# A change to a kernel

A Trainium2 kernel in raw Bass for eight cores. Each change is traced through the code before it is run; then its result is given, and at the end why.

## The inputs

From the reference program:

~~~python
D_MODEL = 1024
BATCH = 16
SEQ = 2048
DEPTH = 2
N_A_LAYERS = DEPTH // 2
N_B_LAYERS = DEPTH - N_A_LAYERS
LRU_WIDTH = 1344
LRU_BLOCKS = 8
LRU_BLOCK_DIM = LRU_WIDTH // LRU_BLOCKS
LRU_CONV_WIDTH = 4
RG_C = 8.0
N_HEADS = 16
N_KV_HEADS = 2
HEAD_DIM = 64
GROUP = N_HEADS // N_KV_HEADS
ROPE_DIM = HEAD_DIM // 4
ROPE_THETA = 500000.0
WINDOW = 128
BLOCK = 128
D_FF = 3 * D_MODEL
FFN_CONV_WIDTH = 3
EPS = 1e-6
MAX_POS_OFFSET = 4096
MASK_VALUE = -1e30
def setup_inputs(seed: int = 0) -> dict:
    key = jax.random.key(seed)
    ks = jax.random.split(key, 32)
    f32 = jnp.float32
    def nrm(k, shape, fan_in):
        return jax.random.normal(k, shape, f32) * (fan_in ** -0.5)
    def gain(k, shape):
        return 1.0 + 0.05 * jax.random.normal(k, shape, f32)
    def bias(k, shape):
        return 0.02 * jax.random.normal(k, shape, f32)
    x = jax.random.normal(ks[0], (BATCH, SEQ, D_MODEL), f32)
    offsets = jax.random.randint(ks[1], (BATCH, 1), 0, MAX_POS_OFFSET, dtype=jnp.int32)
    positions = (offsets + jnp.arange(SEQ, dtype=jnp.int32)[None, :]).astype(jnp.int32)
    u = jax.random.uniform(ks[2], (N_A_LAYERS, LRU_WIDTH), f32, minval=0.9, maxval=0.999)
    s_a = u ** (1.0 / RG_C)
    lam = jnp.log(s_a) - jnp.log1p(-s_a)
    qkv_w = N_HEADS * HEAD_DIM
    kv_w = N_KV_HEADS * HEAD_DIM
    return {
        "x": x,
        "positions": positions,
        "a_norm": gain(ks[3], (N_A_LAYERS, D_MODEL)),
        "a_w_gate": nrm(ks[4], (N_A_LAYERS, D_MODEL, LRU_WIDTH), D_MODEL),
        "a_w_in": nrm(ks[5], (N_A_LAYERS, D_MODEL, LRU_WIDTH), D_MODEL),
        "a_conv_w": nrm(ks[6], (N_A_LAYERS, LRU_CONV_WIDTH, LRU_WIDTH), LRU_CONV_WIDTH),
        "a_conv_b": bias(ks[7], (N_A_LAYERS, LRU_WIDTH)),
        "a_w_rg": nrm(ks[8], (N_A_LAYERS, LRU_BLOCKS, LRU_BLOCK_DIM, LRU_BLOCK_DIM), LRU_BLOCK_DIM),
        "a_b_rg": bias(ks[9], (N_A_LAYERS, LRU_WIDTH)),
        "a_w_ig": nrm(ks[10], (N_A_LAYERS, LRU_BLOCKS, LRU_BLOCK_DIM, LRU_BLOCK_DIM), LRU_BLOCK_DIM),
        "a_b_ig": bias(ks[11], (N_A_LAYERS, LRU_WIDTH)),
        "a_lam": lam,
        "a_w_out": nrm(ks[12], (N_A_LAYERS, LRU_WIDTH, D_MODEL), LRU_WIDTH),
        "kv_norm": gain(ks[13], (D_MODEL,)),
        "w_k": nrm(ks[14], (D_MODEL, kv_w), D_MODEL),
        "w_v": nrm(ks[15], (D_MODEL, kv_w), D_MODEL),
        "k_norm": gain(ks[16], (HEAD_DIM,)),
        "b_norm": gain(ks[17], (N_B_LAYERS, D_MODEL)),
        "b_w_q": nrm(ks[18], (N_B_LAYERS, D_MODEL, qkv_w), D_MODEL),
        "q_norm": gain(ks[19], (N_B_LAYERS, HEAD_DIM)),
        "sinks": 0.5 * jax.random.normal(ks[20], (N_B_LAYERS, N_HEADS), f32),
        "b_w_o": nrm(ks[21], (N_B_LAYERS, qkv_w, D_MODEL), qkv_w),
        "f_norm": gain(ks[22], (DEPTH, D_MODEL)),
        "f_w_up": nrm(ks[23], (DEPTH, D_MODEL, 2 * D_FF), D_MODEL),
        "f_conv_w": nrm(ks[24], (DEPTH, FFN_CONV_WIDTH, 2 * D_FF), FFN_CONV_WIDTH),
        "f_conv_b": bias(ks[25], (DEPTH, 2 * D_FF)),
        "f_w_down": nrm(ks[26], (DEPTH, D_FF, D_MODEL), D_FF),
    }
~~~

## The kernel

This version passes the check below. Parts that the changes do not touch are left out, as marked.

~~~python
import numpy as np
import concourse.bass as bass
import concourse.mybir as mybir
from contextlib import ExitStack
from concourse.bass_utils import run_bass_kernel_spmd
F32 = mybir.dt.float32
BF16 = mybir.dt.bfloat16
I32 = mybir.dt.int32
AF = mybir.ActivationFunctionType
ALU = mybir.AluOpType
NCORES = 8
D = 1024
S = 2048
NSEQ = 2
T = 512
NT = S // T
NB = T // 128
KD = D // 128
LW = 1344
LWP = 1408
NJ = LWP // 128
LBLK = 168
FF = 3072
NPAIR = FF // 128
NH = 16
HD = 64
NCH = KD + 1
EPS = 1e-6
ROPE_DIM = 16
NF = ROPE_DIM // 2
NPC = 128 // NF
ROPE_THETA = 500000.0
TWO_PI = float(2 * np.pi)
NG = 4
NW = 5
TAB_EXP = "natural_log_exp_and_others"
TAB_GELU = "gelu_apprx_tanh_and_others"
def gate_tile_list():
    tiles = []
    for j in range(NJ):
        c0, c1 = j * 128, min(j * 128 + 128, LW)
        b0, b1 = c0 // LBLK, (c1 - 1) // LBLK
        r0, r1 = b0 * LBLK, (b1 + 1) * LBLK
        tiles.append(list(range(r0 // 128, (r1 - 1) // 128 + 1)))
    return tiles
GT = gate_tile_list()
NGT = sum(len(g) for g in GT)
RI_AT = [2 * 128 * 128 * sum(len(g) for g in GT[:j]) for j in range(NJ + 1)]
def attn_jobs(t):
    jobs = []
    for i in range(NB):
        nb = t * NB + i
        kbs = [kb for kb in (nb - 1, nb) if kb >= 0]
        for g in range(2):
            for hg in range(2):
                for n, kb in enumerate(kbs):
                    jobs.append((i, g, hg, n, kb, len(kbs)))
    return jobs
WROWS = {"w_in": 704, "w_gate": 704, "w_ri": 2 * NGT * 8, "w_out": 704, "w_up0": 3072, "w_down0": 1536,
         "w_k": 64, "w_v": 64, "w_q": 512, "w_o": 512, "w_up1": 3072, "w_down1": 1536}
NSTAGE = 3
def light_tiles(u):
    if u[0] == "rin":
        return [("w_in", u[3] * 128 * 1024, 1024)]
    if u[0] == "rgate":
        return [("w_gate", u[3] * 128 * 1024, 1024), ("w_ri", RI_AT[u[3]], 256 * len(GT[u[3]]))]
    if u[0] == "rout":
        return [("w_out", u[3] * 128 * NJ * 128, NJ * 128)]
    if u[0] == "proj":
        return [("w_k", 0, 1024)] if u[3] == 0 else [("w_q", (u[3] - 1) * 128 * 1024, 1024)]
    if u[0] == "vproj":
        return [("w_v", 0, 1024)]
    if u[0] == "oproj":
        return [("w_o", u[3] * 128 * 1024, 1024)]
    return []
# ... lines 76 to 100 left out
def head_of(light, s, t):
    squares = [("lsq", s, t, light, KD - 1)] if light == "a" else [("lsq", s, t, light, None)]
    norm = [("lnorm", s, t, light)]
    products = [("kxn", s, t), ("lxn", s, t, light)] if light == "a" else [("lxn", s, t, light)]
    return squares, norm, products
def r_plan(s, t):
    plan = {k: [] for k in range(-1, 33)}
    plan[-1] = ([("rhalo", s, t)] if t else []) + [("rin", s, t, j) for j in range(7)]
    g0, g1, g2 = (0, 1, 2, 3), (4, 5, 6, 7), (8, 9, 10)
    plan[0] = [("rin", s, t, 7)]
    plan[1] = [("rin", s, t, 8)]
    for i in range(4):
        plan[2 + i] = [("rgate", s, t, i)]
    plan[6] = [("rexp", s, t, g0)]
    plan[7] = [("rin", s, t, 9), ("rsqrt", s, t, g0[:2])]
    plan[8] = [("rsqrt", s, t, g0[2:]), ("rscan", s, t, 0), ("rin", s, t, 10)]
    plan[9] = [("rscan", s, t, 1)]
    plan[10] = [("rscan", s, t, 2), ("rgate", s, t, 4)]
    plan[11] = [("rscan", s, t, 3), ("rgate", s, t, 5)]
    plan[12] = [("rgate", s, t, 6)]
    plan[13] = [("rgate", s, t, 7)]
    plan[14] = [("rexp", s, t, g1)]
    plan[15] = [("rsqrt", s, t, g1[:2])]
    plan[16] = [("rsqrt", s, t, g1[2:]), ("rscan", s, t, 4)]
    plan[17] = [("rscan", s, t, 5)]
    plan[18] = [("rscan", s, t, 6), ("rgate", s, t, 8)]
    plan[19] = [("rscan", s, t, 7), ("rgate", s, t, 9)]
    plan[20] = [("rgate", s, t, 10)]
    plan[21] = [("rexp", s, t, g2)]
    plan[22] = [("rsqrt", s, t, g2[:2])]
    plan[23] = [("rsqrt", s, t, g2[2:]), ("rscan", s, t, 8)]
    plan[24] = [("rscan", s, t, 9)]
    plan[25] = [("rscan", s, t, 10)]
    plan[28] = [("rout", s, t, 0)]
    plan[29] = [("rout", s, t, 1)]
    plan[30] = [("rout", s, t, 2)]
    plan[32] = [("rout", s, t, m) for m in range(3, KD)]
    return plan
def a_plan(s, t):
    plan = {k: [] for k in range(-1, 33)}
    def chain(n):
        return ([("proj", s, t, n)] if n < NCH else []) + ([("ms", s, t, n - 1)] if 0 <= n - 1 < NCH else []) + (
            [("rot", s, t, n - 2)] if 0 <= n - 2 < NCH else [])
    plan[-1] = [("rope", s, t)] + chain(0) + [("vproj", s, t)] + chain(1)
    for i in range(9):
        plan[i] = chain(2 + i)
    jobs = jobs_in_twos(t)
    steps = [NPAIR - 1] + [k / 2 for k in range(2 * NPAIR, 2 * 32)]
    values = []
    for at, two in zip(steps, jobs):
# ... lines 151 to 153 left out
    plan[steps[len(jobs)]] = plan.get(steps[len(jobs)], []) + values + sums_of(values, t)
    plan[32] += [("oproj", s, t, m) for m in range(KD)]
    return plan
def jobs_in_twos(t):
    n = len(attn_jobs(t))
    return [(jn, jn + 1) for jn in range(0, n, 2)]
def sums_of(values, t):
    jobs = attn_jobs(t)
    return [("normo",) + u[1:] for u in values if jobs[u[3]][3] == jobs[u[3]][5] - 1]
def merge(a, b):
    out = []
    ia = ib = 0
    while ia < len(a) or ib < len(b):
        if ib >= len(b) or (ia < len(a) and (ia + 1) * len(b) <= (ib + 1) * len(a)):
            out.append(a[ia])
            ia += 1
        else:
            out.append(b[ib])
            ib += 1
    return out
def schedule():
    order = [("xload", 0, 0)] + [("x", 0, 0, blk) for blk in range(NB)] + [("xload", 1, 0)]
    order += [("lsq", 0, 0, "r", None), ("lnorm", 0, 0, "r"), ("lxn", 0, 0, "r")]
    n_slots = 4 * NT * 2 // 2 + 1
    for k in range(n_slots):
        light = ("r" if (k // 2) % 2 == 0 else "a", k % 2, k // 4) if k < n_slots - 1 else None
        ffn = ((k + 1) % 2, ((k - 1) // 2) % 2, (k - 1) // 4) if k >= 1 else None
        plan = {i: [] for i in range(-1, 33)}
# ... lines 182 to 186 left out
        if ffn:
            s, l, t = ffn
            if light and light[0] == "r":
                at_norm, at_xn = 2 + (light[2] > 0), 4 + (light[2] > 0)
            else:
                at_norm, at_xn = (4, 5) if light else (0, 0)
            lead.insert(min(at_xn, len(lead)), ("fxn", s, l, t))
            lead.insert(min(at_norm, len(lead)), ("fnorm", s, l, t))
            if t:
# ... lines 196 to 262 left out
def build_program():
    nc = bass.Bass("TRN2", target_bir_lowering=False, dynamic_dma_scratch_size=1024)
    es = ExitStack()
    order = schedule()
    def dram_in(name, shape, dt=F32):
        return nc.dram_tensor(name, list(shape), dt, kind="ExternalInput").ap()
    def dram_tmp(name, shape, dt):
        return nc.dram_tensor(name, list(shape), dt, kind="Internal").ap()
    x_d = dram_in("x", [NSEQ, S, D])
    pos_d = dram_in("pos", [NSEQ, S], I32)
    y_d = nc.dram_tensor("y", [NSEQ, S, D], F32, kind="ExternalOutput").ap()
# ... lines 274 to 285 left out
    ARENA = 57040 * 4
    arena_t = es.enter_context(nc.sbuf_tensor("arena", [128, ARENA // 4], F32))
    base = nc.sbuf_base - ARENA
    place = {"at": base}
    def buf(name, shape, dtype):
        size = int(np.prod(shape)) * (4 if dtype in (F32, I32) else 2)
        tensor = nc.alloc_sbuf_tensor_at(name, [128] + list(shape), dtype, offset=place["at"])
        place["at"] += (size + 31) // 32 * 32
        assert place["at"] <= base + ARENA, name
        return tensor[:]
# ... lines 296 to 299 left out
    gains = buf("gains_s", [5, KD], F32)
# ... lines 301 to 321 left out
    f_xn = buf("fxn", [KD, T], BF16)
    f_rstd = buf("frstd", [T], F32)
    at = place["at"]
    f_sq = buf("fsq", [KD, T], BF16)
    PC = NSEQ * S // NPC
# ... lines 327 to 335 left out
    at = place["at"]
# ... lines 337 to 340 left out
    l_xn = buf("lxn", [KD, T], BF16)
    l_rstd = buf("lrstd", [T], F32)
# ... lines 343 to 349 left out
    ra_at = place["at"]
# ... lines 351 to 355 left out
    end = place["at"]
# ... lines 357 to 359 left out
    rec_s = [buf(f"rec{i}", [256], F32) for i in range(2)]
    assert place["at"] <= two
    place["at"] = one
    xnk = buf("xnk", [KD, T], BF16)
    assert place["at"] == ra_at
    l_sq = buf("lsq", [KD, T], BF16)
    place["at"] = two
    attT = buf("attT", [KD, T], BF16)
# ... lines 368 to 370 left out
    stage = [buf(f"stage{i}", [2048], F32) for i in range(NSTAGE - 1)]
# ... lines 372 to 374 left out
    place["at"] = one
    cmatf = buf("cmatf", [3, 128], F32)
    place["at"] = end
    psum_t = es.enter_context(nc.psum_tensor("psum", [128, 8 * 512], F32))
    ps = [psum_t[:, b * 512:(b + 1) * 512] for b in range(8)]
    def semaphore(name):
        return es.enter_context(nc.semaphore(name))
    bank_full = [semaphore(f"bank_full{b}") for b in range(8)]
    bank_free = [semaphore(f"bank_free{b}") for b in range(8)]
    const_in = semaphore("const_in")
    cmat_in = semaphore("cmat_in")
    cmat_set = semaphore("cmat_set")
    cst_set = semaphore("cst_set")
    rder_step = semaphore("rder_step")
    rder_act = semaphore("rder_act")
    sk_set = semaphore("sk_set")
    skb_set = semaphore("skb_set")
    stage_in = [semaphore(f"stage_in{i}") for i in range(NSTAGE)]
    w_cast = semaphore("w_cast")
    lw_out = [semaphore(f"lw_out{i}") for i in range(NW)]
    wup_out = [semaphore(f"wup_out{i}") for i in range(3)]
    wd_out = [semaphore(f"wd_out{i}") for i in range(2)]
    xin_in = [semaphore(f"xin_in{i}") for i in range(NB)]
    yo_out = [semaphore(f"yo_out{i}") for i in range(2)]
    lsq_full = semaphore("lsq_full")
    fsq_full = semaphore("fsq_full")
    lrstd_full = semaphore("lrstd_full")
    frstd_full = semaphore("frstd_full")
    lxn_full = semaphore("lxn_full")
    kxn_full = semaphore("kxn_full")
    fxn_full = semaphore("fxn_full")
    rstd_ln = semaphore("rstd_ln")
    lw_in = [semaphore(f"lw_in{i}") for i in range(NW)]
    acc_full = semaphore("acc_full")
    rtail_full = semaphore("rtail_full")
    rhalo_step = semaphore("rhalo_step")
    conv_step = semaphore("conv_step")
    xr_full = semaphore("xr_full")
    tuh_full = semaphore("tuh_full")
    a_full = semaphore("a_full")
    a2_full = semaphore("a2_full")
    sqrt_ln = semaphore("sqrt_ln")
    sqrt_full = semaphore("sqrt_full")
    u_full = semaphore("u_full")
    y_full = semaphore("y_full")
    state_full = semaphore("state_full")
    ob_full = semaphore("ob_full")
    wup_in = [semaphore(f"wup_in{i}") for i in range(3)]
    wd_in = [semaphore(f"wd_in{i}") for i in range(2)]
    facc_full = semaphore("facc_full")
    ftail_full = semaphore("ftail_full")
    fhalo_step = semaphore("fhalo_step")
    tap_full = semaphore("tap_full")
    halo_full = semaphore("halo_full")
    gelu_full = semaphore("gelu_full")
    actb_full = semaphore("actb_full")
    posi_in = semaphore("posi_in")
    rope_step = semaphore("rope_step")
    sin_full = semaphore("sin_full")
    rope_out = semaphore("rope_out")
    rope_set = semaphore("rope_set")
    rope_in = semaphore("rope_in")
    qsq_full = semaphore("qsq_full")
    rq_ln = semaphore("rq_ln")
    rq_full = semaphore("rq_full")
    head_step = semaphore("head_step")
    rot_full = semaphore("rot_full")
    prob_full = semaphore("prob_full")
    mask_full = semaphore("mask_full")
    pt_free = semaphore("pt_free")
    rec_ln = semaphore("rec_ln")
    rec_full = semaphore("rec_full")
    def cw(j, i):
        return recc[:, j, i:i + 1]
    N_CONST = 7
    nth, kinds = {}, {}
    for u in order:
        nth[u] = kinds.get(u[0], 0)
# ... lines 453 to 464 left out
        elif u[0] in ("lnorm", "fnorm"):
# ... lines 466 to 471 left out
    def before(kind, u):
        i = where[u]
        while i > 0:
            i -= 1
            if order[i][0] == kind:
                return order[i]
        return None
    where = {u: i for i, u in enumerate(order)}
    lw_list, lw_no = [], {}
    for u in order:
        for i, (n, first, cols) in enumerate(light_tiles(u)):
# ... lines 483 to 487 left out
    def lay_out(ring_tiles, ring, size, halves):
        n_load, n_store, cast = [0] * size, [0] * size, [None] * size
        for n, key in enumerate(ring_tiles):
            if (key[0], 0) in wc_no if halves == 2 else key in wc_no:
                n_store[n % size] += halves
                cast[n % size] = src_cast[(ring, n)] = wc_no[(key[0], 1) if halves == 2 else key]
            else:
                n_load[n % size] += 1
            loads_of[(ring, n)], stores_of[(ring, n)] = n_load[n % size], n_store[n % size]
            last_cast[(ring, n)] = cast[n % size]
    lay_out([t[:2] for t in lw_list], "light", NW, 1)
    lay_out([(u, 0) for u in order if u[0] == "up"], "up", 3, 1)
    lay_out([(u, 0) for u in order if u[0] == "down"], "down", 2, 2)
    def tile_of(u):
        _, ring, v, i = u
        if ring == "light":
            n = lw_no[(v, i)]
            _, _, name, first, cols = lw_list[n]
            return ring, n, lw[n % NW][:, 0:cols], lw_out[n % NW], name, first, cols, 0, cols
        n = nth[v]
        _, _, l, _, c = v
        if ring == "up":
            return ring, n, wup_s[n % 3].rearrange("p a g b -> p (a g b)"), wup_out[n % 3], f"w_up{l}", c * 128 * 2048, 2048, 0, 2048
        half = NPAIR * 64
        return (ring, n, wd_s[n % 2].rearrange("p a b -> p (a b)")[:, i * half:(i + 1) * half], wd_out[n % 2], f"w_down{l}",
                c * 128 * NPAIR * 128, NPAIR * 128, i * half, half)
    def user_before(ring, n):
        if ring == "light":
            if n < NW:
                return None
            old, oi = lw_list[n - NW][:2]
            return old + ("gate" if oi == 0 else "ig",) if old[0] == "rgate" else old
        if ring == "up":
            return up_order[n - 3] + (1,) if n >= 3 else None
        return down_order[n - 2] if n >= 2 else None
    bank_of = {}
    bank_uses = [0] * 8
    def tensor_program(pe):
        pe.wait_ge(const_in, 16 * N_CONST)
        pe.wait_ge(cmat_set, 1)
        ring = {"n": 0}
        def take(b, key):
            n = bank_uses[b]
            bank_uses[b] = n + 1
            bank_of[key] = (b, n + 1)
            if n > 0:
                pe.wait_ge(bank_free[b], n)
            return ps[b]
        def light_bank():
            ring["n"] += 1
            return 4 + (ring["n"] - 1) % 4
        def light_weight(u, i):
            n = lw_no[(u, i)]
            if ("light", n) in src_cast:
                pe.wait_ge(w_cast, src_cast[("light", n)] + 1)
            else:
                pe.wait_ge(lw_in[n % NW], 16 * loads_of[("light", n)])
            return lw[n % NW].rearrange("p (a b) -> p a b", b=128)
        for u in order:
# ... lines 547 to 573 left out
            elif kind == "lnorm":
# ... lines 575 to 577 left out
                for k in range(KD):
                    pe.wait_ge(lsq_full, lsq_no[(s, t, lk, k)])
                    i = pe.matmul(bk, ones_bf, l_sq[:, k, :], start=k == 0, stop=k == KD - 1)
                i.then_inc(bank_full[b])
# ... lines 582 to 588 left out
            elif kind == "rin":
# ... lines 590 to 592 left out
                bk = take(b, u)
                for k in range(KD):
                    if j == 0:
                        pe.wait_ge(lxn_full, KD * nth[("lxn", s, t, "r")] + k + 1)
                    i = pe.matmul(bk, w[:, k, :], l_xn[:, k, :], start=k == 0, stop=k == KD - 1)
                i.then_inc(bank_full[b])
            elif kind == "rgate":
# ... lines 600 to 615 left out
            elif kind == "rout":
# ... lines 617 to 620 left out
                for k in range(NJ):
                    if m == 0:
                        pe.wait_ge(ob_full, nth[("rscan", s, t, k)] + 1)
                    i = pe.matmul(bk, w[:, k, :], xo[:, k, :], start=k == 0, stop=k == NJ - 1)
                i.then_inc(bank_full[b])
            elif kind == "up":
# ... lines 627 to 629 left out
                if ("up", n) in src_cast:
                    pe.wait_ge(w_cast, src_cast[("up", n)] + 1)
                else:
                    pe.wait_ge(wup_in[n % 3], 16 * loads_of[("up", n)])
                for g in range(2):
                    b = 2 * (c % 2) + g
                    bk = take(b, u + (g,))
                    for k in range(KD):
                        if c == 0 and g == 0:
                            pe.wait_ge(fxn_full, KD * nth[("fxn", s, l, t)] + k + 1)
                        i = pe.matmul(bk, w[:, k, g, :], f_xn[:, k, :], start=k == 0, stop=k == KD - 1)
                    i.then_inc(bank_full[b])
            elif kind in ("down0", "down"):
# ... lines 643 to 645 left out
                if kind == "down0":
                    take(b, ("down", s, l, t, m))
                    if ("down", n) in src_cast:
                        pe.wait_ge(w_cast, src_cast[("down", n)] + 1)
                    else:
                        pe.wait_ge(wd_in[n % 2], 16 * loads_of[("down", n)])
# ... lines 652 to 657 left out
            elif kind == "proj":
# ... lines 659 to 661 left out
                bk = take(b, u)
                for k in range(KD):
                    if n == 0:
                        pe.wait_ge(kxn_full, KD * nth[("kxn", s, t)] + k + 1)
                        i = pe.matmul(bk, w[:, k, :], xnk[:, k, :], start=k == 0, stop=k == KD - 1)
                    else:
                        if n == 1:
                            pe.wait_ge(lxn_full, KD * nth[("lxn", s, t, "a")] + k + 1)
                        i = pe.matmul(bk, w[:, k, :], l_xn[:, k, :], start=k == 0, stop=k == KD - 1)
                i.then_inc(bank_full[b])
            elif kind == "vproj":
                w = light_weight(u, 0)
                bk = take(6, u)
                for blk in range(NB):
                    for k in range(KD):
                        i = pe.matmul(bk[:, blk * 128:(blk + 1) * 128], xnk[:, k, blk * 128:(blk + 1) * 128], w[:, k, :],
                                      start=k == 0, stop=k == KD - 1)
                i.then_inc(bank_full[6])
            elif kind == "ms":
                _, s, t, n = u
                bk = take(6, u)
                pe.wait_ge(qsq_full, nth[("proj", s, t, n)] + 1)
                pe.matmul(bk, bones_bf, head_s[n % 5]["qsq"], start=True, stop=True).then_inc(bank_full[6])
            elif kind == "rot":
# ... lines 686 to 690 left out
            elif kind == "score":
# ... lines 692 to 694 left out
                if jn == 0:
                    pe.wait_ge(rot_full, nth[("rot", s, t, KD)] + 1)
                b = 4 + jn % 2
                bk = take(b, u)
# ... lines 699 to 742 left out
    def scalar_program(act):
        now = {"table": ""}
        def table(name):
            if now["table"] != name:
                act.preload_act_table_set(name)
                now["table"] = name
        act.wait_ge(const_in, 16 * N_CONST)
        act.wait_ge(cst_set, 4)
        table(TAB_EXP)
        act.activation(out=tmpc, in_=recc[:, :, 7], func=AF.Exp, scale=-1.0).then_inc(rder_act)
        act.wait_ge(rder_act, 1)
        act.activation(out=tmpc, in_=tmpc, func=AF.Ln, bias=C1).then_inc(rder_act)
        act.activation(out=sk[0:1, :], in_=sk[0:1, :], func=AF.Exp).then_inc(sk_set)
        act.wait_ge(rder_step, 3)
        def rstd_of(u, rstd, full, n_used, used):
            b, n = bank_of[u]
            table(TAB_EXP)
            if n_used:
                act.wait_ge(used, n_used)
            act.wait_ge(bank_full[b], n)
            act.activation(out=rstd, in_=ps[b], func=AF.Ln, bias=CE, scale=1.0 / D).then_inc(bank_free[b])
            act.wait_ge(bank_free[b], n)
            act.activation(out=rstd, in_=rstd, func=AF.Exp, scale=-0.5).then_inc(full)
        n_rec = 0
        for u in order:
# ... lines 768 to 784 left out
            elif kind == "o":
# ... lines 786 to 790 left out
                else:
                    act.wait_ge(w_cast, len(wc_list))
                act.activation(out=yo[blk % 2][:, 0, :], in_=ps[b], func=AF.Copy).then_inc(bank_free[b])
            elif kind == "store":
# ... lines 795 to 800 left out
            elif kind == "lsq":
                _, s, t, lk, m = u
                if m is None or m == 0:
                    last = before("rscan", u)
                    if last is not None:
                        act.wait_ge(y_full, nth[last] + 1)
                if m is None:
                    banks = {}
# ... lines 809 to 817 left out
                    act.wait_ge(bank_free[b], n)
                    act.activation(out=l_sq[:, m, :], in_=h[s][:, m, :], func=AF.Square).then_inc(lsq_full)
            elif kind == "lnorm":
                n_used = KD * sum(1 for v in order[:where[u]] if v[0] == "lxn")
                rstd_of(u, l_rstd, lrstd_full, n_used, lxn_full)
            elif kind == "fsq":
                _, s, l, t, m = u
                b, n = bank_of[("rout" if l == 0 else "oproj", s, t, m)]
# ... lines 826 to 830 left out
                act.wait_ge(bank_free[b], n)
                act.activation(out=f_sq[:, m, :], in_=h[s][:, m, :], func=AF.Square).then_inc(fsq_full)
            elif kind == "fnorm":
                n_used = KD * sum(1 for v in order[:where[u]] if v[0] == "fxn")
                rstd_of(u, f_rstd, frstd_full, n_used, fxn_full)
            elif kind == "rin":
                _, s, t, j = u
                n_in = nth[u]
# ... lines 839 to 847 left out
            elif kind == "rgate":
# ... lines 849 to 853 left out
                if older:
                    act.wait_ge(ob_full, older[-1] + 1)
                b, n = bank_of[u + ("gate",)]
                act.wait_ge(bank_full[b], n)
# ... lines 858 to 958 left out
                n_rec += 1
                act.wait_ge(rec_ln, n_rec)
                act.activation(out=rec, in_=rec, func=AF.Exp, scale=-1.0).then_inc(rec_full)
    def vector_program(dve):
        for col, val in ((0, EPS), (1, 0.25), (2, 1.0), (3, -float(np.pi))):
            dve.memset(cst[:, col:col + 1], val).then_inc(cst_set)
        dve.wait_ge(cmat_in, 16)
        dve.tensor_copy(out=cmat, in_=cmatf).then_inc(cmat_set)
        dve.wait_ge(const_in, 16 * N_CONST)
        dve.wait_ge(rder_act, 2)
        for i, (in0, mul) in enumerate(((tmpc, -4.0), (recc[:, :, 5], 0.5), (recc[:, :, 6], 0.5))):
            dve.tensor_scalar(out=rder[:, i, :], in0=in0, scalar1=mul, scalar2=None, op0=ALU.mult,
                              op1=ALU.bypass).then_inc(rder_step)
        dve.wait_ge(sk_set, 1)
        dve.tensor_copy(out=skb[0:1, :], in_=sk[0:1, :]).then_inc(skb_set)
        n_cv = n_tap = n_rope = n_rec = n_hs = 0
        def add_to_h(u, s, m):
            b, n = bank_of[u]
            dve.wait_ge(bank_full[b], n)
            dve.tensor_tensor(out=h[s][:, m, :], in0=ps[b], in1=h[s][:, m, :], op=ALU.add).then_inc(bank_free[b])
        def normalise(s, gi, xn, rstd, full):
            for k in range(KD):
                dve.scalar_tensor_tensor(out=xn[:, k, :], in0=h[s][:, k, :], scalar=gains[:, gi, k:k + 1], in1=rstd,
                                         op0=ALU.mult, op1=ALU.mult).then_inc(full)
        for u in order:
            kind = u[0]
            if kind == "x":
# ... lines 986 to 990 left out
            elif kind == "o":
# ... lines 992 to 996 left out
                else:
                    dve.wait_ge(w_cast, len(wc_list))
                dve.tensor_copy(out=yo[blk % 2][:, 1, :], in_=ps[b]).then_inc(bank_free[b])
            elif kind == "kxn":
                _, s, t = u
                dve.wait_ge(lrstd_full, nth[("lnorm", s, t, "a")] + 1)
                last = before("score", u)
                if last is not None:
                    b, n = bank_of[last]
                    dve.wait_ge(bank_full[b], n)
                last = before("rscan", u)
                dve.wait_ge(ob_full, nth[last] + 1)
                normalise(s, 2, xnk, l_rstd, kxn_full)
            elif kind == "lxn":
                _, s, t, lk = u
                dve.wait_ge(lrstd_full, nth[("lnorm", s, t, lk)] + 1)
                for old in ("rgate", "proj"):
                    last = before(old, u)
                    if last is not None:
                        b, n = bank_of[last + ("gate",) if old == "rgate" else last]
                        dve.wait_ge(bank_full[b], n)
                normalise(s, 0 if lk == "r" else 3, l_xn, l_rstd, lxn_full)
            elif kind == "fxn":
                _, s, l, t = u
                dve.wait_ge(frstd_full, nth[("fnorm", s, l, t)] + 1)
                last = before("up", u)
                if last is not None:
                    b, n = bank_of[last + (1,)]
                    dve.wait_ge(bank_full[b], n)
                normalise(s, 1 if l == 0 else 4, f_xn, f_rstd, fxn_full)
            elif kind == "rin":
                _, s, t, j = u
                n_in = nth[u]
# ... lines 1030 to 1033 left out
                for i in range(2):
                    dve.scalar_tensor_tensor(out=acc[:, 1 + i:T], in0=bk[:, 0:T - 1 - i], scalar=cw(j, 2 - i),
                                             in1=acc[:, 1 + i:T], op0=ALU.mult, op1=ALU.add).then_inc(conv_step)
                    n_cv += 1
                    dve.wait_ge(conv_step, n_cv)
                dve.scalar_tensor_tensor(out=xo[:, j + 2, 3:T], in0=bk[:, 0:T - 3], scalar=cw(j, 0), in1=acc[:, 3:T],
                                         op0=ALU.mult, op1=ALU.add).then_inc(bank_free[b])
                if t == 0:
                    dve.tensor_copy(out=xo[:, j + 2, 0:3], in_=acc[:, 0:3]).then_inc(xr_full)
# ... lines 1043 to 1110 left out
            elif kind == "ms":
# ... lines 1112 to 1115 left out
                dve.wait_ge(rq_full, nth[u] + 1)
                dve.wait_ge(qsq_full, nth[("proj", s, t, n)] + 1)
                dve.scalar_tensor_tensor(out=hs["qnb"], in0=ps[b], scalar=gain, in1=hs["rq"], op0=ALU.mult,
                                         op1=ALU.mult).then_inc(bank_free[b])
            elif kind == "rot":
                _, s, t, n = u
                hs = head_s[n % 5]
                b, nn = bank_of[u]
                if n == 0:
                    dve.wait_ge(rope_in, 128 * (nth[("rope", s, t)] + 1))
                dve.wait_ge(bank_full[b], nn)
                dve.tensor_tensor(out=hs["qsq"], in0=ps[b], in1=St, op=ALU.mult).then_inc(bank_free[b])
                dve.tensor_tensor(out=hs["qnb"], in0=hs["qnb"], in1=Ct, op=ALU.mult).then_inc(head_step)
                n_hs += 1
                dve.wait_ge(bank_free[b], nn)
# ... lines 1131 to 1133 left out
            elif kind == "normo":
# ... lines 1135 to 1141 left out
                dve.tensor_tensor(out=attT[:, pr0:pr0 + 2, i_ * 128:(i_ + 1) * 128],
                                  in0=ps[b][:, 0:256].rearrange("p (a b) -> p a b", a=2),
                                  in1=rec.rearrange("p (a b) -> p a b", a=2), op=ALU.mult).then_inc(bank_free[b])
    def gpsimd_program(pool):
        n_rh = n_fh = 0
        for u in order:
            kind = u[0]
            if kind == "ropecalc":
                pool.memset(Ct, 1.0).then_inc(rope_set)
                pool.memset(St, 0.0).then_inc(rope_set)
            elif kind == "wc":
                k = nth[u]
                ring, n, dst, out_sem, _, _, _, at, cols = tile_of(u)
                pool.wait_ge(stage_in[k % NSTAGE], 16 * (k // NSTAGE + 1))
                old = user_before(ring, n)
                if old is not None:
                    b, nn = bank_of[old]
                    pool.wait_ge(bank_full[b], nn)
                stored = stores_of[(ring, n)] - (2 if ring == "down" else 1)
                if stored:
                    pool.wait_ge(out_sem, 16 * stored)
                pool.tensor_copy(out=dst, in_=stage[k % NSTAGE][:, 0:cols]).then_inc(w_cast)
            elif kind == "rhalo":
                _, s, t = u
                pool.wait_ge(rtail_full, nth[("rin", s, t - 1, NJ - 1)] + 1)
                last = before("rin", u)
                pool.wait_ge(xr_full, nth[last] + 1)
                tl = tails_r[s]
                def tap(out, x, w):
                    pool.tensor_tensor(out=out, in0=tl[:, :, x], in1=recc[:, :, w], op=ALU.mult).then_inc(rhalo_step)
                tap(hal_r[:, :, 0], 2, 2)
                tap(hal_r[:, :, 1], 2, 1)
# ... lines 1174 to 1250 left out
        for dst, src in ((identf, identf_d), (gains, gains_d.rearrange("p (a b) -> p a b", a=5)),
                         (recc, recc_d.rearrange("p (a b) -> p a b", a=NJ)),
                         (ffnc, ffnc_d.rearrange("p (a b c) -> p a b c", a=2, b=48)), (qkg, qkg_d), (invf, invf_d),
                         (sk[0:1, :], sinks_d)):
# ... lines 1255 to 1260 left out
        def rows_of(w, first, cols):
            return w[first:first + 128 * cols].rearrange("(p f) -> p f", p=128)
        def store_casts(upto):
            while at_store["n"] <= upto:
                k = at_store["n"]
                _, _, src, out_sem, name, first, cols, at, part = tile_of(wc_list[k])
                sp.wait_ge(w_cast, k + 1)
                sp.dma_start(out=rows_of(wb[name], first, cols)[:, at:at + part], in_=src).then_inc(out_sem, 16)
                at_store["n"] = k + 1
# ... lines 1270 to 1354 left out
def _img(w, kc):
    K, N = w.shape
    assert K == kc * 128
    return np.ascontiguousarray(w.reshape(kc, 128, N).transpose(1, 0, 2).reshape(128, kc * N))
def prepare_shared(inp):
# ... lines 1360 to 1364 left out
    def chunked_cols(w):
        return np.ascontiguousarray(w.reshape(KD, 128, NJ, 128).transpose(2, 1, 0, 3).reshape(NJ, 128, KD * 128))
# ... lines 1367 to 1371 left out
        blk = np.asarray(inp[key][0], f)
# ... lines 1373 to 1396 left out
    def vimg(v, kc):
        return np.asarray(v, f).reshape(kc, 128).T
    gains = np.stack([vimg(inp["a_norm"][0], KD), vimg(inp["f_norm"][0], KD), vimg(inp["kv_norm"], KD),
                      vimg(inp["b_norm"][0], KD), vimg(inp["f_norm"][1], KD)], 1)
    o["gains"] = np.ascontiguousarray(gains.reshape(128, 5 * KD))
    def padv(v):
        return np.pad(np.asarray(v, f), (0, pad))
# ... lines 1404 to 1417 left out
    o["qk_g"] = np.ascontiguousarray(np.stack([np.tile(qn, 2), np.tile(kn, 2)], 1))
# ... lines 1419 to 1424 left out
    R = np.zeros((128, 128), f)
# ... lines 1426 to 1436 left out
_CACHE = {}
# ... lines 1438 to 1454 left out
~~~

## The check

Each version is built for the chip and then run in the instruction-level simulator with its race detector on. The run must end, and the outputs must be finite and agree with the reference within bounds. A version can fail by a data race, a semaphore race, a deadlock, NaN or inf, wrong values, a read of memory that it has not written, or a refusal by the build. The simulator fills memory that was never written with NaN and refuses most reads of bytes that still belong to an earlier tile.

## Change 1, to the kernel above

~~~diff
--- before.py
+++ after.py
@@ -59,6 +59,7 @@
 WROWS = {"w_in": 704, "w_gate": 704, "w_ri": 2 * NGT * 8, "w_out": 704, "w_up0": 3072, "w_down0": 1536,
          "w_k": 64, "w_v": 64, "w_q": 512, "w_o": 512, "w_up1": 3072, "w_down1": 1536}
 NSTAGE = 3
+KV = 6
 def light_tiles(u):
     if u[0] == "rin":
         return [("w_in", u[3] * 128 * 1024, 1024)]
@@ -101,7 +102,7 @@
 def head_of(light, s, t):
     squares = [("lsq", s, t, light, KD - 1)] if light == "a" else [("lsq", s, t, light, None)]
     norm = [("lnorm", s, t, light)]
-    products = [("kxn", s, t), ("lxn", s, t, light)] if light == "a" else [("lxn", s, t, light)]
+    products = [("lxn", s, t, light)]
     return squares, norm, products
 def r_plan(s, t):
     plan = {k: [] for k in range(-1, 33)}
@@ -141,9 +142,10 @@
     def chain(n):
         return ([("proj", s, t, n)] if n < NCH else []) + ([("ms", s, t, n - 1)] if 0 <= n - 1 < NCH else []) + (
             [("rot", s, t, n - 2)] if 0 <= n - 2 < NCH else [])
-    plan[-1] = [("rope", s, t)] + chain(0) + [("vproj", s, t)] + chain(1)
+    plan[-1] = [("rope", s, t), ("proj", s, t, 0), ("vproj", s, t), ("proj", s, t, 1), ("ms", s, t, 0), ("ms", s, t, 1),
+                ("proj", s, t, 2), ("rot", s, t, 0)]
     for i in range(9):
-        plan[i] = chain(2 + i)
+        plan[i] = chain(3 + i)
     jobs = jobs_in_twos(t)
     steps = [NPAIR - 1] + [k / 2 for k in range(2 * NPAIR, 2 * 32)]
     values = []
@@ -189,7 +191,7 @@
             if light and light[0] == "r":
                 at_norm, at_xn = 2 + (light[2] > 0), 4 + (light[2] > 0)
             else:
-                at_norm, at_xn = (4, 5) if light else (0, 0)
+                at_norm, at_xn = (6, 7) if light else (0, 0)
             lead.insert(min(at_xn, len(lead)), ("fxn", s, l, t))
             lead.insert(min(at_norm, len(lead)), ("fnorm", s, l, t))
             if t:
@@ -360,8 +362,7 @@
     rec_s = [buf(f"rec{i}", [256], F32) for i in range(2)]
     assert place["at"] <= two
     place["at"] = one
-    xnk = buf("xnk", [KD, T], BF16)
-    assert place["at"] == ra_at
+    place["at"] = ra_at
     l_sq = buf("lsq", [KD, T], BF16)
     place["at"] = two
     attT = buf("attT", [KD, T], BF16)
@@ -401,8 +402,9 @@
     lrstd_full = semaphore("lrstd_full")
     frstd_full = semaphore("frstd_full")
     lxn_full = semaphore("lxn_full")
-    kxn_full = semaphore("kxn_full")
     fxn_full = semaphore("fxn_full")
+    lxn_rest = semaphore("lxn_rest")
+    fxn_rest = semaphore("fxn_rest")
     rstd_ln = semaphore("rstd_ln")
     lw_in = [semaphore(f"lw_in{i}") for i in range(NW)]
     acc_full = semaphore("acc_full")
@@ -522,6 +524,11 @@
         return down_order[n - 2] if n >= 2 else None
     bank_of = {}
     bank_uses = [0] * 8
+    def of_xn(eng, full, rest, n, k):
+        if k < KV:
+            eng.wait_ge(full, KV * n + k + 1)
+        else:
+            eng.wait_ge(rest, (KD - KV) * n + k - KV + 1)
     def tensor_program(pe):
         pe.wait_ge(const_in, 16 * N_CONST)
         pe.wait_ge(cmat_set, 1)
@@ -593,7 +600,7 @@
                 bk = take(b, u)
                 for k in range(KD):
                     if j == 0:
-                        pe.wait_ge(lxn_full, KD * nth[("lxn", s, t, "r")] + k + 1)
+                        of_xn(pe, lxn_full, lxn_rest, nth[("lxn", s, t, "r")], k)
                     i = pe.matmul(bk, w[:, k, :], l_xn[:, k, :], start=k == 0, stop=k == KD - 1)
                 i.then_inc(bank_full[b])
             elif kind == "rgate":
@@ -636,7 +643,7 @@
                     bk = take(b, u + (g,))
                     for k in range(KD):
                         if c == 0 and g == 0:
-                            pe.wait_ge(fxn_full, KD * nth[("fxn", s, l, t)] + k + 1)
+                            of_xn(pe, fxn_full, fxn_rest, nth[("fxn", s, l, t)], k)
                         i = pe.matmul(bk, w[:, k, g, :], f_xn[:, k, :], start=k == 0, stop=k == KD - 1)
                     i.then_inc(bank_full[b])
             elif kind in ("down0", "down"):
@@ -662,21 +669,17 @@
                 bk = take(b, u)
                 for k in range(KD):
                     if n == 0:
-                        pe.wait_ge(kxn_full, KD * nth[("kxn", s, t)] + k + 1)
-                        i = pe.matmul(bk, w[:, k, :], xnk[:, k, :], start=k == 0, stop=k == KD - 1)
-                    else:
-                        if n == 1:
-                            pe.wait_ge(lxn_full, KD * nth[("lxn", s, t, "a")] + k + 1)
-                        i = pe.matmul(bk, w[:, k, :], l_xn[:, k, :], start=k == 0, stop=k == KD - 1)
+                        of_xn(pe, lxn_full, lxn_rest, nth[("lxn", s, t, "a")], k)
+                    i = pe.matmul(bk, w[:, k, :], l_xn[:, k, :], start=k == 0, stop=k == KD - 1)
                 i.then_inc(bank_full[b])
             elif kind == "vproj":
                 w = light_weight(u, 0)
-                bk = take(6, u)
+                bk = take(7, u)
                 for blk in range(NB):
                     for k in range(KD):
-                        i = pe.matmul(bk[:, blk * 128:(blk + 1) * 128], xnk[:, k, blk * 128:(blk + 1) * 128], w[:, k, :],
+                        i = pe.matmul(bk[:, blk * 128:(blk + 1) * 128], l_xn[:, k, blk * 128:(blk + 1) * 128], w[:, k, :],
                                       start=k == 0, stop=k == KD - 1)
-                i.then_inc(bank_full[6])
+                i.then_inc(bank_full[7])
             elif kind == "ms":
                 _, s, t, n = u
                 bk = take(6, u)
@@ -754,11 +757,12 @@
         act.activation(out=tmpc, in_=tmpc, func=AF.Ln, bias=C1).then_inc(rder_act)
         act.activation(out=sk[0:1, :], in_=sk[0:1, :], func=AF.Exp).then_inc(sk_set)
         act.wait_ge(rder_step, 3)
-        def rstd_of(u, rstd, full, n_used, used):
+        def rstd_of(u, rstd, full, n_used, used, rest):
             b, n = bank_of[u]
             table(TAB_EXP)
             if n_used:
-                act.wait_ge(used, n_used)
+                of_xn(act, used, rest, n_used - 1, KV - 1)
+                of_xn(act, used, rest, n_used - 1, KD - 1)
             act.wait_ge(bank_full[b], n)
             act.activation(out=rstd, in_=ps[b], func=AF.Ln, bias=CE, scale=1.0 / D).then_inc(bank_free[b])
             act.wait_ge(bank_free[b], n)
@@ -818,8 +822,8 @@
                     act.wait_ge(bank_free[b], n)
                     act.activation(out=l_sq[:, m, :], in_=h[s][:, m, :], func=AF.Square).then_inc(lsq_full)
             elif kind == "lnorm":
-                n_used = KD * sum(1 for v in order[:where[u]] if v[0] == "lxn")
-                rstd_of(u, l_rstd, lrstd_full, n_used, lxn_full)
+                n_used = sum(1 for v in order[:where[u]] if v[0] == "lxn")
+                rstd_of(u, l_rstd, lrstd_full, n_used, lxn_full, lxn_rest)
             elif kind == "fsq":
                 _, s, l, t, m = u
                 b, n = bank_of[("rout" if l == 0 else "oproj", s, t, m)]
@@ -831,8 +835,8 @@
                 act.wait_ge(bank_free[b], n)
                 act.activation(out=f_sq[:, m, :], in_=h[s][:, m, :], func=AF.Square).then_inc(fsq_full)
             elif kind == "fnorm":
-                n_used = KD * sum(1 for v in order[:where[u]] if v[0] == "fxn")
-                rstd_of(u, f_rstd, frstd_full, n_used, fxn_full)
+                n_used = sum(1 for v in order[:where[u]] if v[0] == "fxn")
+                rstd_of(u, f_rstd, frstd_full, n_used, fxn_full, fxn_rest)
             elif kind == "rin":
                 _, s, t, j = u
                 n_in = nth[u]
@@ -959,6 +963,13 @@
                 n_rec += 1
                 act.wait_ge(rec_ln, n_rec)
                 act.activation(out=rec, in_=rec, func=AF.Exp, scale=-1.0).then_inc(rec_full)
+    def normalise(eng, ks, s, gi, xn, rstd, full):
+        for k in ks:
+            if gi is None:
+                eng.tensor_tensor(out=xn[:, k, :], in0=h[s][:, k, :], in1=rstd, op=ALU.mult).then_inc(full)
+            else:
+                eng.scalar_tensor_tensor(out=xn[:, k, :], in0=h[s][:, k, :], scalar=gains[:, gi, k:k + 1], in1=rstd,
+                                         op0=ALU.mult, op1=ALU.mult).then_inc(full)
     def vector_program(dve):
         for col, val in ((0, EPS), (1, 0.25), (2, 1.0), (3, -float(np.pi))):
             dve.memset(cst[:, col:col + 1], val).then_inc(cst_set)
@@ -976,10 +987,6 @@
             b, n = bank_of[u]
             dve.wait_ge(bank_full[b], n)
             dve.tensor_tensor(out=h[s][:, m, :], in0=ps[b], in1=h[s][:, m, :], op=ALU.add).then_inc(bank_free[b])
-        def normalise(s, gi, xn, rstd, full):
-            for k in range(KD):
-                dve.scalar_tensor_tensor(out=xn[:, k, :], in0=h[s][:, k, :], scalar=gains[:, gi, k:k + 1], in1=rstd,
-                                         op0=ALU.mult, op1=ALU.mult).then_inc(full)
         for u in order:
             kind = u[0]
             if kind == "x":
@@ -997,16 +1004,6 @@
                 else:
                     dve.wait_ge(w_cast, len(wc_list))
                 dve.tensor_copy(out=yo[blk % 2][:, 1, :], in_=ps[b]).then_inc(bank_free[b])
-            elif kind == "kxn":
-                _, s, t = u
-                dve.wait_ge(lrstd_full, nth[("lnorm", s, t, "a")] + 1)
-                last = before("score", u)
-                if last is not None:
-                    b, n = bank_of[last]
-                    dve.wait_ge(bank_full[b], n)
-                last = before("rscan", u)
-                dve.wait_ge(ob_full, nth[last] + 1)
-                normalise(s, 2, xnk, l_rstd, kxn_full)
             elif kind == "lxn":
                 _, s, t, lk = u
                 dve.wait_ge(lrstd_full, nth[("lnorm", s, t, lk)] + 1)
@@ -1015,7 +1012,7 @@
                     if last is not None:
                         b, n = bank_of[last + ("gate",) if old == "rgate" else last]
                         dve.wait_ge(bank_full[b], n)
-                normalise(s, 0 if lk == "r" else 3, l_xn, l_rstd, lxn_full)
+                normalise(dve, range(KV), s, 0 if lk == "r" else None, l_xn, l_rstd, lxn_full)
             elif kind == "fxn":
                 _, s, l, t = u
                 dve.wait_ge(frstd_full, nth[("fnorm", s, l, t)] + 1)
@@ -1023,7 +1020,7 @@
                 if last is not None:
                     b, n = bank_of[last + (1,)]
                     dve.wait_ge(bank_full[b], n)
-                normalise(s, 1 if l == 0 else 4, f_xn, f_rstd, fxn_full)
+                normalise(dve, range(KV), s, 1 if l == 0 else 4, f_xn, f_rstd, fxn_full)
             elif kind == "rin":
                 _, s, t, j = u
                 n_in = nth[u]
@@ -1143,6 +1140,7 @@
                                   in0=ps[b][:, 0:256].rearrange("p (a b) -> p a b", a=2),
                                   in1=rec.rearrange("p (a b) -> p a b", a=2), op=ALU.mult).then_inc(bank_free[b])
     def gpsimd_program(pool):
+        pool.wait_ge(const_in, 16 * N_CONST)
         n_rh = n_fh = 0
         for u in order:
             kind = u[0]
@@ -1151,7 +1149,7 @@
                 pool.memset(St, 0.0).then_inc(rope_set)
             elif kind == "wc":
                 k = nth[u]
-                ring, n, dst, out_sem, _, _, _, at, cols = tile_of(u)
+                ring, n, dst, out_sem, name, _, _, at, cols = tile_of(u)
                 pool.wait_ge(stage_in[k % NSTAGE], 16 * (k // NSTAGE + 1))
                 old = user_before(ring, n)
                 if old is not None:
@@ -1160,7 +1158,30 @@
                 stored = stores_of[(ring, n)] - (2 if ring == "down" else 1)
                 if stored:
                     pool.wait_ge(out_sem, 16 * stored)
-                pool.tensor_copy(out=dst, in_=stage[k % NSTAGE][:, 0:cols]).then_inc(w_cast)
+                src = stage[k % NSTAGE][:, 0:cols]
+                if name in ("w_k", "w_v", "w_q"):
+                    gain = gains[:, 3 if name == "w_q" else 2, :].unsqueeze(2).broadcast_to([128, KD, 128])
+                    pool.tensor_tensor(out=dst.rearrange("p (a b) -> p a b", a=KD), in0=src.rearrange("p (a b) -> p a b", a=KD),
+                                       in1=gain, op=ALU.mult).then_inc(w_cast)
+                else:
+                    pool.tensor_copy(out=dst, in_=src).then_inc(w_cast)
+            elif kind == "lxn":
+                _, s, t, lk = u
+                pool.wait_ge(lrstd_full, nth[("lnorm", s, t, lk)] + 1)
+                for old in ("rgate", "proj"):
+                    last = before(old, u)
+                    if last is not None:
+                        b, n = bank_of[last + ("gate",) if old == "rgate" else last]
+                        pool.wait_ge(bank_full[b], n)
+                normalise(pool, range(KV, KD), s, 0 if lk == "r" else None, l_xn, l_rstd, lxn_rest)
+            elif kind == "fxn":
+                _, s, l, t = u
+                pool.wait_ge(frstd_full, nth[("fnorm", s, l, t)] + 1)
+                last = before("up", u)
+                if last is not None:
+                    b, n = bank_of[last + (1,)]
+                    pool.wait_ge(bank_full[b], n)
+                normalise(pool, range(KV, KD), s, 1 if l == 0 else 4, f_xn, f_rstd, fxn_rest)
             elif kind == "rhalo":
                 _, s, t = u
                 pool.wait_ge(rtail_full, nth[("rin", s, t - 1, NJ - 1)] + 1)
~~~

### Trace

1. Hunks in order.
   - `KV = 6` is added.
   - `head_of` drops `kxn`.
   - `a_plan` now leads with rope, proj0, vproj, proj1, ms0, ms1, proj2, rot0, then `chain(3 + i)`.
   - fnorm/fxn in an `a` slot move to indices 6 and 7.
   - `xnk` is gone, and `l_sq` is placed from `ra_at`.
   - `kxn_full` is gone; `lxn_rest` and `fxn_rest` are new.
   - `of_xn` splits the waits of rin, up and proj.
   - vproj reads `l_xn` and takes bank 7.
   - `rstd_of` waits on both counts.
   - `normalise` takes an engine and a range of chunks.
   - Pool waits for constants, folds gains into w_k, w_v and w_q at the cast, and does chunks 6 and 7 of lxn and fxn.

2. Semaphore numbers. DVE makes 6 increments per lxn and Pool makes 2.
   - For n = 0, k = 0..5 waits `full` for 1..6, and k = 6, 7 waits `rest` for 1, 2.
   - For n = 3, k = 0 waits `full` for 19, k = 5 for 24, and k = 7 waits `rest` for 8.
   - `rstd_of` with three earlier uses calls `of_xn` with n = 2: `full` ≥ 18 and `rest` ≥ 6, which is every earlier read of rstd.
   - Each semaphore has one incrementing engine. The counts are right for fxn too.

3. Does the new plan cover each unit once? The lead holds proj 0 to 2, ms 0 to 1 and rot 0. `chain(3)` is proj3, ms2, rot1; `chain(8)` is proj8, ms7, rot6; `chain(9)` is ms8, rot7; `chain(10)` is rot8; `chain(11)` is empty. With NCH = 9 nothing is lost or repeated.

4. Does Pool read chunks 6 and 7 of h before they are final? Pool waits `lrstd_full`. ACT increments it after waiting for lnorm's `bank_full`; PE reached that after `lsq_full`; the printed ACT Square waits `bank_free[b]`, which the DVE add to h increments. fxn has the same chain through `fsq_full` and `frstd_full`. The lsq form with m = None has its waits left out, but the chunk set it squares is unchanged. The reads are ordered.

5. Can h be overwritten while Pool still reads it? The next `add_to_h` for that sequence after lxn is rout or oproj, which waits for PE's `bank_full`. PE already waited `lxn_rest` for k = 6, 7 at rin j = 0 or proj n = 0, earlier in its stream. For fxn, up c = 0, g = 0 waits `fxn_rest` before down. Writes of a later input tile come through PE work after these. Matmuls complete in program order, as the Trainium skill's TensorE page states, so these chains hold.

6. Writes to `l_xn` on two engines. They touch disjoint chunks, and Pool repeats DVE's waits on the last rgate and proj banks. vproj is a new reader; the next lxn waits for proj 8, which PE issues after vproj. vproj waits for no chunk of `l_xn` itself, but proj 0 precedes it on PE and waited for all eight chunks. `f_xn` is guarded by the last up, second bank, on both engines.

7. Waits lost with kxn: the last score's `bank_full` and the last rscan's `ob_full`. Did they also protect the head buffers that overlay the r arena? Take slot 2, light a for sequence 0. Slot 1 holds rout of sequence 1; rout m = 0 waits `ob_full` for all 11 scans on PE, at plan[28], before proj 0. So `bank_full` of proj 0 implies the scans ended. Old scores likewise precede proj 0 on PE. `xnk` itself, the buffer those waits served, has no writer left. `l_sq` keeps its address: the removed assertion put the end of `xnk` at `ra_at`, and its write still waits `y_full`. The protection survives through PE.

8. PSUM: can bank 7 for vproj, or ms0 then ms1 in bank 6, block? `take` waits for every earlier release and counts uses at run of the builder. ms1 needs ms0's bank released, which needs no later PE work. proj2 now follows both ms units, so the release of proj 0's bank by DVE's ms0 is earlier in order than before. The banks of proj, rot and fnorm and the evacuation of vproj are left out. The old order already had proj0 and proj1 live before ms0 in bank 6, so they hold two banks other than 6; whether one is bank 7 is unseen. A lookup in `bank_of` is the form every printed consumer uses.

9. fnorm and fxn. Inserting fxn at 7, then fnorm at 6, gives ms1, fnorm, proj2, fxn, rot0 if the lead is plan[-1]. fnorm still precedes fxn. ACT and DVE meet them in the same order, so no engine waits for work behind its own place.

10. Pool as a new link before PE: could a cast ahead of lxn in Pool's stream wait for a user behind lxn? `user_before` gives the earlier tenant of the slot. The placement in with_casts is left out. If casts stand after that tenant, every dependency points backward in `order`, as for the other units. No printed line shows a forward one.

11. Gain folding. `gains` is [128, 5, 8], with `vimg` giving element [p, k] for row k*128 + p; the weight tile is [p, k, 128] and meets `l_xn[:, k, :]`. The broadcast view is [128, 8, 128], 1024 elements, equal to source and destination. Index 3 is b_norm for w_q and index 2 is kv_norm for w_k and w_v, matching the old `normalise(s, 2, ...)` and `normalise(s, 3, ...)`. `store_casts` stores the same scaled tile, so reloads carry the gain once. lxn for `a` passes None, so no gain is applied twice. The algebra is the reference's, with only bf16 rounding moved.

12. Pool's operands. All are in SBUF: h, rstd, gains, stage, xn. PSUM, which GpSimd cannot access, is not touched. `gains` is among the seven constant DMAs, and Pool now waits 16 * 7 = 112 before anything. Is `scalar_tensor_tensor` legal on GpSimd? The Trainium skill's GPSIMD page covers `tensor_tensor` and general elementwise work but does not say for this form. This stays a modest risk of a refusal.

13. Weighing. No certain fault was found. The riskiest new access is Pool's read of h and write of chunks 6 and 7; Pool's own waits and `of_xn` at the first consumer close it, and `rstd_of`'s two waits close its read of rstd. Remaining doubts are the Pool form of `scalar_tensor_tensor`, and unseen bank choices and cast placement. The forecast is a pass.

Verdict before the run: it passes the check (chance of passing: 77 in 100).

### Result

The version was refused by the build.

~~~text
ValueError: I-34860: Engine Pool is invalid for TensorScalarPtr instruction. Must be DVE. A scalar_tensor_tensor runs only on the Vector engine (DVE), and the compiler refuses the program. Use nc.vector.scalar_tensor_tensor
  line 1464, in kernel: _CACHE["nc"] = build_program()
  line 1372, in build_program: block.gpsimd(gpsimd_program)
  line 1176, in gpsimd_program: normalise(pool, range(KV, KD), s, 0 if lk == "r" else None, l_xn, l_rstd, lxn_rest)
  line 971, in normalise: eng.scalar_tensor_tensor(out=xn[:, k, :], in0=h[s][:, k, :], scalar=gains[:, gi, k:k + 1], in1=rstd,
~~~

## Trying a fix

The message says that Engine Pool is invalid for TensorScalarPtr, the form that `scalar_tensor_tensor` takes. Step 12 left that legality open. The first Pool `lxn` is an "r" one, so `gi` is 0 and `normalise` takes its else branch at line 971, called from line 1176. The added Pool calls set it off; `fxn`, with `gi` 1 or 4, would meet the same refusal. A repair that leaves chunks 6 and 7 to Pool must apply these gains without that instruction. Folding them into `w_in`, `w_gate`, `w_up0` and `w_up1` at the cast extends the change's own treatment of `w_k`, `w_v` and `w_q`. Multiplying twice on Pool would need another ordered step. Then `normalise` is one `tensor_tensor` for both engines.

~~~diff
--- before.py
+++ after.py
@@ -964,11 +964,7 @@
                 act.wait_ge(rec_ln, n_rec)
                 act.activation(out=rec, in_=rec, func=AF.Exp, scale=-1.0).then_inc(rec_full)
-    def normalise(eng, ks, s, gi, xn, rstd, full):
+    def normalise(eng, ks, s, xn, rstd, full):
         for k in ks:
-            if gi is None:
-                eng.tensor_tensor(out=xn[:, k, :], in0=h[s][:, k, :], in1=rstd, op=ALU.mult).then_inc(full)
-            else:
-                eng.scalar_tensor_tensor(out=xn[:, k, :], in0=h[s][:, k, :], scalar=gains[:, gi, k:k + 1], in1=rstd,
-                                         op0=ALU.mult, op1=ALU.mult).then_inc(full)
+            eng.tensor_tensor(out=xn[:, k, :], in0=h[s][:, k, :], in1=rstd, op=ALU.mult).then_inc(full)
     def vector_program(dve):
         for col, val in ((0, EPS), (1, 0.25), (2, 1.0), (3, -float(np.pi))):
@@ -1013,5 +1009,5 @@
                         b, n = bank_of[last + ("gate",) if old == "rgate" else last]
                         dve.wait_ge(bank_full[b], n)
-                normalise(dve, range(KV), s, 0 if lk == "r" else None, l_xn, l_rstd, lxn_full)
+                normalise(dve, range(KV), s, l_xn, l_rstd, lxn_full)
             elif kind == "fxn":
                 _, s, l, t = u
@@ -1021,5 +1017,5 @@
                     b, n = bank_of[last + (1,)]
                     dve.wait_ge(bank_full[b], n)
-                normalise(dve, range(KV), s, 1 if l == 0 else 4, f_xn, f_rstd, fxn_full)
+                normalise(dve, range(KV), s, f_xn, f_rstd, fxn_full)
             elif kind == "rin":
                 _, s, t, j = u
@@ -1160,6 +1156,7 @@
                     pool.wait_ge(out_sem, 16 * stored)
                 src = stage[k % NSTAGE][:, 0:cols]
-                if name in ("w_k", "w_v", "w_q"):
-                    gain = gains[:, 3 if name == "w_q" else 2, :].unsqueeze(2).broadcast_to([128, KD, 128])
+                gi = {"w_in": 0, "w_gate": 0, "w_up0": 1, "w_k": 2, "w_v": 2, "w_q": 3, "w_up1": 4}.get(name)
+                if gi is not None:
+                    gain = gains[:, gi, :].unsqueeze(2).broadcast_to([128, KD, cols // KD])
                     pool.tensor_tensor(out=dst.rearrange("p (a b) -> p a b", a=KD), in0=src.rearrange("p (a b) -> p a b", a=KD),
                                        in1=gain, op=ALU.mult).then_inc(w_cast)
@@ -1174,5 +1171,5 @@
                         b, n = bank_of[last + ("gate",) if old == "rgate" else last]
                         pool.wait_ge(bank_full[b], n)
-                normalise(pool, range(KV, KD), s, 0 if lk == "r" else None, l_xn, l_rstd, lxn_rest)
+                normalise(pool, range(KV, KD), s, l_xn, l_rstd, lxn_rest)
             elif kind == "fxn":
                 _, s, l, t = u
@@ -1182,5 +1179,5 @@
                     b, n = bank_of[last + (1,)]
                     pool.wait_ge(bank_full[b], n)
-                normalise(pool, range(KV, KD), s, 1 if l == 0 else 4, f_xn, f_rstd, fxn_rest)
+                normalise(pool, range(KV, KD), s, f_xn, f_rstd, fxn_rest)
             elif kind == "rhalo":
                 _, s, t = u
~~~

No Pool call now issues the refused instruction, and every count of increments stays. Up tiles have 2048 columns, so each gain covers 256 of them; light tiles have 128. The printed matmuls pair chunk k with its gain; the left-out `w_gate` matmul likely does too. Folding only moves bf16 rounding. The broadcast view was not yet shown to build, and a left-out bank choice or cast placement may hide a deadlock or race. A pass is more likely than not. Chance of passing: 74 in 100.

The patched version passed the check.

The pass confirms that the build accepts Pool's `tensor_tensor` form and the broadcast gains; the patched version was not run on a chip. The patch cures the fault for the check and adds no order. It gives up gain folding limited to `w_k`, `w_v` and `w_q`, and DVE's fused product. The try guessed at the left-out `w_gate` matmul; the pass agrees with that guess, though no run tested this fold alone. No other printed place needs mending.

## Why change 1 failed

The rule comes from the message: `scalar_tensor_tensor` "runs only on the Vector engine (DVE)". Before the change `normalise` stood inside `vector_program` and issued on `dve` alone. That kept its instruction form on the engine that has it, and no wait or count was involved.

On a chip. The build refuses this version, so no program exists and nothing reaches a chip.

The trace in hindsight. Step 12 went wrong. It asked "Is `scalar_tensor_tensor` legal on GpSimd?" and closed the question as "a modest risk of a refusal". Nothing had established legality; the deciding instruction form was left open, yet step 13 forecast a pass. In the printed code before the change, every printed `scalar_tensor_tensor` is on `dve`, while the printed Pool compute instructions are `memset`, `tensor_copy` and `tensor_tensor`; the printed Pool halo `tap` multiplies by a `recc` slice with `tensor_tensor`. That contrast marked the new form as untested on Pool.

Step 13's "No certain fault was found" fell with it. Step 11's folded gains, on the legal `tensor_tensor`, stand in the patched version and are extended there to `w_in`, `w_gate`, `w_up0` and `w_up1`. The `of_xn` counts of step 2 stand too. Step 8 has a slip without consequence: ms0 stood before proj2 in the old order too; what moved ahead of proj2 is ms1, which uses proj 1.

To carry over. When a helper is generalised over engines, check each instruction form in each branch against the new engine, and treat `scalar_tensor_tensor` on Pool as refused by the build. A form that the passing code uses only on one engine is an open question on another until its legality there is known.
